# A change to a kernel

A Trainium2 kernel in raw Bass. Each change is traced through the code before it is run; then its result is given, and at the end why.

## The inputs

From the reference program:

~~~python
D_MODEL = 1024
BATCH = 1
SEQ = 1024
DEPTH = 1
HEAD_DIM = 64
POOL_WINDOWS = (2, 4, 8, 16)
POOL_GROUP_DIM = D_MODEL // 16
POOL_DIM = len(POOL_WINDOWS) * POOL_GROUP_DIM
ATTN_GROUPS = ((128, 1), (512, 4), (2048, 16))
N_ATTN_HEADS = (D_MODEL - POOL_DIM) // HEAD_DIM
HEADS_PER_GROUP = N_ATTN_HEADS // len(ATTN_GROUPS)
ATTN_DIM = N_ATTN_HEADS * HEAD_DIM
D_MIX = POOL_DIM + ATTN_DIM
D_IN = POOL_DIM + 3 * ATTN_DIM
D_FF = 64 * int(math.ceil(8 * D_MODEL / (3 * 64)))
RMS_EPS = 1e-6
kernel_name = "hymba_pool_dilated_alibi_macaron"
_drawn_inputs = setup_inputs
def setup_inputs(seed: int = 0) -> dict:
    key = jax.random.key(seed)
    ks = jax.random.split(key, 20)
    f32 = jnp.float32
    def nrm(k, shape, fan_in):
        return jax.random.normal(k, shape, f32) * (fan_in ** -0.5)
    def gain(k, n):
        return 1.0 + 0.02 * jax.random.normal(k, (DEPTH, n), f32)
    return {
        "x": jax.random.normal(ks[0], (BATCH, SEQ, D_MODEL), f32),
        "g_ffn1_pre": gain(ks[1], D_MODEL),
        "w1_gate": nrm(ks[2], (DEPTH, D_MODEL, D_FF), D_MODEL),
        "w1_up": nrm(ks[3], (DEPTH, D_MODEL, D_FF), D_MODEL),
        "w1_down": nrm(ks[4], (DEPTH, D_FF, D_MODEL), D_FF),
        "g_ffn1_post": gain(ks[5], D_MODEL),
        "g_mix_pre": gain(ks[6], D_MODEL),
        "w_in": nrm(ks[7], (DEPTH, D_MODEL, D_IN), D_MODEL),
        "w_pool_lin": nrm(ks[8], (DEPTH, len(POOL_WINDOWS), POOL_GROUP_DIM, POOL_GROUP_DIM), POOL_GROUP_DIM),
        "pool_scale": gain(ks[9], POOL_DIM),
        "w_out": nrm(ks[10], (DEPTH, D_MIX, D_MODEL), D_MIX),
        "g_mix_post": gain(ks[11], D_MODEL),
        "g_ffn2_pre": gain(ks[12], D_MODEL),
        "w2_gate": nrm(ks[13], (DEPTH, D_MODEL, D_FF), D_MODEL),
        "w2_up": nrm(ks[14], (DEPTH, D_MODEL, D_FF), D_MODEL),
        "w2_down": nrm(ks[15], (DEPTH, D_FF, D_MODEL), D_FF),
        "g_ffn2_post": gain(ks[16], D_MODEL),
    }
def setup_inputs(seed=0):
    import zlib
    import numpy as np
    out = dict(_drawn_inputs(seed))
    spreads = {}
    factors = {'g_ffn1_pre': 3.802,
     'g_ffn1_post': 5.631,
     'g_mix_pre': 3.698,
     'pool_scale': 12.003,
     'g_mix_post': 11.96,
     'g_ffn2_pre': 20.5,
     'g_ffn2_post': 36.563}
    for name, (base, spread) in spreads.items():
        noise = np.random.default_rng([zlib.crc32(name.encode()), seed]).standard_normal(out[name].shape)
        drawn = base * np.exp(spread * noise) if base else spread * noise
        out[name] = __import__('jax').numpy.asarray(drawn.astype(out[name].dtype))
    for name, factor in factors.items():
        out[name] = (out[name] * factor).astype(out[name].dtype)
    return out
~~~

## The kernel

This version passes the check below. Parts that the changes do not touch are left out, as marked.

~~~python
from contextlib import ExitStack
import numpy as np
import concourse.bass as bass
from concourse import mybir
F32 = mybir.dt.float32
F32R = mybir.dt.float32r
ALU = mybir.AluOpType
ACT = mybir.ActivationFunctionType
AX = mybir.AxisListType
P = 128
SEQ, D = 1024, 1024
HALF = SEQ // 2
HT = HALF // P
DT = D // P
# ... lines 15 to 18 left out
HEAD = 64
NGROUP, HPG = 3, 4
POOL_DIM = D // 4
POOL_WINDOWS = (2, 4, 8, 16)
DILATION = (1, 4, 16)
N_HEADS = NGROUP * HPG
SIDE = 64
RMS_EPS = 1e-6
QK_SCALE = HEAD ** -0.5
MASKED = 1e30
NT = SEQ // P
NTILES = NGROUP * NT
PAD = max(POOL_WINDOWS) // 2
# ... lines 32 to 34 left out
RAW_SLOTS, SPLIT_SLOTS = 4, 2
# ... lines 36 to 38 left out
IN_UNITS = (POOL_DIM + 3 * N_HEADS * HEAD) // P
OUT_UNITS = DT
# ... lines 41 to 45 left out
IN_U0 = [_starts[4], _starts[5]]
OUT_U0 = _starts[6]
# ... lines 48 to 53 left out
LO_CREDIT, USED_CREDIT, H_CREDIT, Z_CREDIT = RAW_SLOTS, SPLIT_SLOTS, 2, 2
ACC_ORDER = (2, 3, 0, 1)
_groups = [2 + 6 * a + 2 * g + e for g in range(NGROUP) for a in range(3) for e in range(2)]
IN_COLS = [_groups + [0, 1], [0, 1] + _groups]
STEPS = NTILES + 3
SCHEDULE = {
# ... lines 60 to 67 left out
    (13, "mid"): [("step", 9)], (13, "end"): [("step", 10)],
    (14, "mid"): [("v", 8)], (14, "end"): [("v", 9)],
    (15, "mid"): [("v", 10)], (15, "end"): [("v", 11), ("step", 11)],
    (16, "mid"): [("step", 12)], (16, "end"): [("step", 13)],
    (17, "mid"): [("step", 14)], (17, "end"): [("step", 15)],
# ... lines 73 to 86 stand in the diff
    u = u0 + k
    if isinstance(t, int):
        t, u = 0, u + BLOCK * t
    tails = sum(1 for v in TAIL_UNITS if v <= u and v % RAW_SLOTS == u % RAW_SLOTS)
# ... lines 91 to 107 left out
def layer_program(nc, io, out, xs1, xs2):
    ctx = ExitStack()
    with ctx:
        def sb(name, shape, dt=F32):
            return ctx.enter_context(nc.sbuf_tensor(name, shape, dt))
        def sem(name):
            return ctx.enter_context(nc.semaphore(name))
        raw = sb("raw", [P, RAW_SLOTS, D])
        w_hi = sb("w_hi", [P, SPLIT_SLOTS, D], F32R)
        w_lo = sb("w_lo", [P, SPLIT_SLOTS, D], F32R)
        with ExitStack() as first:
            y = first.enter_context(nc.sbuf_tensor("y", [P, HT, D], F32))
        with ExitStack() as second:
            u_pad = second.enter_context(nc.sbuf_tensor("u_pad", [P, 2, PAD + SEQ], F32))
            probsT = second.enter_context(nc.sbuf_tensor("probsT", [P, 2, 2, HPG * P], F32))
        sb("region_y", [P, 2 * (PAD + SEQ) + 2 * SEQ])
        with ExitStack() as first:
            x_tile = first.enter_context(nc.sbuf_tensor("x_tile", [P, D], F32))
            xn = first.enter_context(nc.sbuf_tensor("xn", [P, D], F32))
        with ExitStack() as second:
            probs = second.enter_context(nc.sbuf_tensor("probs", [P, 2, HPG, 2 * P], F32))
        sb("region_x", [P, 2 * D])
        with ExitStack() as first:
            g_post = first.enter_context(nc.sbuf_tensor("g_post", [P, D], F32))
            g_pre = first.enter_context(nc.sbuf_tensor("g_pre", [P, D], F32))
        with ExitStack() as second:
            wins = [second.enter_context(nc.sbuf_tensor(f"win{n}", [P, PAD + SEQ], F32)) for n in (0, 1)]
# ... lines 135 to 138 left out
        pool_scale = sb("pool_scale", [P, 2])
        neg_half = sb("neg_half", [P, 1])
        ss1, ms1, r1, ss2, ms2, r2 = (sb(n, [P, HT]) for n in ("ss1", "ms1", "r1", "ss2", "ms2", "r2"))
# ... lines 142 to 144 left out
        nat = sb("nat", [P, 2, NGROUP, NT * HPG])
        m_all = sb("m_all", [P, NT * HPG])
        den_sum = sb("den_sum", [P, NT * HPG])
        with ExitStack() as first:
            x_hi, x_lo = [None, None], [None, None]
            for n in (0, 1):
                x_hi[n] = first.enter_context(nc.sbuf_tensor(f"x_hi{n}", [P, DT, HALF], F32R))
                x_lo[n] = first.enter_context(nc.sbuf_tensor(f"x_lo{n}", [P, DT, HALF], F32R))
        with ExitStack() as second:
# ... lines 154 to 159 stand in the diff
            hs_hi = first.enter_context(nc.sbuf_tensor("hs_hi", [P, SPLIT_SLOTS, HALF], F32R))
            hs_lo = first.enter_context(nc.sbuf_tensor("hs_lo", [P, SPLIT_SLOTS, HALF], F32R))
            sil = first.enter_context(nc.sbuf_tensor("sil", [P, 2, HALF], F32))
            y_b = first.enter_context(nc.sbuf_tensor("y_b", [P, HT, D], F32))
        with ExitStack() as second:
            qk = second.enter_context(nc.sbuf_tensor("qk", [P, 12, SEQ], F32))
            vT = second.enter_context(nc.sbuf_tensor("vT", [P, 6, SEQ], F32))
        with ExitStack() as third:
            mixT = third.enter_context(nc.sbuf_tensor("mixT", [P, DT, SEQ], F32))
# ... lines 169 to 172 left out
        ps = ctx.enter_context(nc.psum_tensor("ps", [P, 8, 512], F32))
        junk = ps[:, 6:8, :].rearrange("p a b -> p (a b)")
        w_loaded = [sem(f"w_loaded{n}") for n in range(RAW_SLOTS)]
        hi_done = sem("hi_done")
        lo_done = sem("lo_done")
        used = sem("used")
# ... lines 179 to 197 left out
        x_in = sem("x_in")
        xnew_done = sem("xnew_done")
        x_out = sem("x_out")
        sq2_done = sem("sq2_done")
# ... lines 202 to 208 left out
        tr_done = sem("tr_done")
        tr_act = sem("tr_act")
# ... lines 211 to 213 left out
        smax_done = sem("smax_done")
        exp_done = sem("exp_done")
        pT_done = sem("pT_done")
        pT_act = sem("pT_act")
        pT_dve = sem("pT_dve")
        pv_done = sem("pv_done")
        o_done = sem("o_done")
        stat_step = sem("stat_step")
# ... lines 222 to 231 stand in the diff
                eng.wait_ge(s, n)
        x_in_dram = io["x"]
        JOBS = [
# ... lines 235 to 246 stand in the diff
        def copy_v(copy, b):
            bank = ps[:, TR_BANK[b], :]
            if 4 <= b < 8:
                c = b - 4
                n = 2 if c < 3 else 1
                copy(b, v_mid[:, 2 * c:2 * c + n, :].rearrange("p a b -> p (a b)"), bank[:, 0:n * HPG * HEAD])
            else:
# ... lines 254 to 260 stand in the diff
            copy(b, *own_half(rows_[:, g - 1, 0, :], ps[0:HPG, TR_BANK[b], :], g, c))
        def copy_o(copy, b):
            g, w, c = (b - TR_O) // 4, (b - TR_O) // 2 % 2, (b - TR_O) % 2
            copy(b, natural(mixT[:, 2 + 2 * g + w, :], g, c), as_permuted(ps[:, TR_BANK[b], :], g))
# ... lines 265 to 270 stand in the diff
            o = o_all[:, g * NT:(g + 1) * NT, :].rearrange("p n (h e) -> p (n h) e", e=HEAD)
            c = coef[:, g * NT * HPG:(g + 1) * NT * HPG].rearrange("p (a o) -> p a o", o=1)
            return eng.tensor_tensor(o, o, c.to_broadcast([P, NT * HPG, HEAD]), ALU.mult)
        block = ctx.enter_context(nc.Block())
        @block.sync
        def _(sp):
            def load(u0, t, k, dst_cols, src):
                sp.wait_ge(lo_done, t * BLOCK + (u0 + k - RAW_SLOTS + 1 + LO_CREDIT))
                slot = (u0 + k) % RAW_SLOTS
                for cols, s in zip(dst_cols, src):
                    sp.dma_start(cols(raw[:, slot, :]), s).then_inc(w_loaded[slot], 16)
# ... lines 282 to 285 left out
            def gate_up(p, u0):
# ... lines 287 to 289 left out
                first = 1 if u0 == 0 else 0
# ... lines 291 to 328 left out
            for p in (2, 3):
                gate_up(2, GU_U0[p])
                rows(io["w2_down"], DOWN_U0[p], DOWN_UNITS, TAIL)
            for i in range(HT):
                sp.wait_ge(*((last_pool, 1) if i == 1 else (last_dve, (1, 0, 2, 3)[i])))
                sp.dma_start(out[HALF + i * P:HALF + (i + 1) * P, :], y[:, i, :]).then_inc(last_out, 16)
            sp.wait_ge(last_out, 16 * HT)
# ... lines 336 to 342 stand in the diff
                w = act.activation(w_hi[:, s, :], raw[:, (u0 + k) % RAW_SLOTS, :], ACT.Copy)
# ... lines 344 to 350 stand in the diff
                    act.wait_ge(y_act, job["need"])
                    act.wait_ge(y_dve, job["need"])
                else:
                    act.wait_ge(y_act, job["y0"] + i + 1)
                    act.wait_ge(y_dve, job["y0"] + i + 1)
                if "Q0" not in job:
                    act.wait_ge(z_done, i + job["P0"])
                act.activation(junk, job["y"][:, bass.ds(i, 1), :].rearrange("p a b -> p (a b)"), ACT.Square,
                               accum_out=ss1[:, 0:1]).then_inc(sq1_done, 1)
            def sq2(i, job, junk=junk, c=0):
                if c == 0:
# ... lines 362 to 372 stand in the diff
                    a = act.activation(x_hi[job["half"]][at], src, ACT.Copy)
                a.then_inc(xhi_done, 1)
            def silu(u0, t, k, f0, j_par, rows_in=slice(0, P), rows_out=slice(0, P)):
                act.wait_ge(used, t * BLOCK + (u0 + k + 1 + USED_CREDIT))
                act.wait_ge(h_done, t * 2 + (f0 + k // 2 - 1 + H_CREDIT))
                act.activation(sil[rows_out, j_par, :], ps[rows_in, 2 * j_par, :], ACT.Silu).then_inc(sil_done, 1)
            def gate_up(p, side=None):
# ... lines 380 to 395 left out
                T = FT // 2
# ... lines 397 to 420 left out
            def project_in(hf, side):
                u0 = IN_U0[hf]
                for l in range(IN_UNITS):
# ... lines 424 to 445 left out
                    else:
                        g, a, e = (col - 2) // 2 % 3, (col - 2) // 6, col % 2
                        if a == 0:
                            scale = QK_SCALE
                        dst = vT[:, 2 * g + e, :] if a == 2 else qk[:, 6 * a + 2 * g + e, :]
                        dst, src = own_half(dst, src, g, hf)
# ... lines 452 to 454 left out
            def tr_copy(b, dst, src):
                act.wait_ge(tr_done, b + 1)
                act.activation(dst, src, ACT.Copy).then_inc(tr_act, 1)
            def exps(n):
                act.wait_ge(smax_done, n + 1)
                nk = P if n >= 2 * NT else 2 * P
                for h in range(HPG):
                    a = act.activation(probs[:, n % 2, h, 0:nk], probs[:, n % 2, h, 0:nk], ACT.Exp,
                                       bias=m_neg[:, n * HPG + h:n * HPG + h + 1],
                                       accum_out=den[:, n * HPG + h:n * HPG + h + 1])
                a.then_inc(exp_done, 1)
            def items(todo):
                for what, n in todo:
                    if what == "step":
                        if 0 <= n - 2 < 2 * NT:
                            act.wait_ge(pT_done, n - 1)
# ... lines 471 to 514 stand in the diff
                        if n == base + 1:
                            sq2(i, JOBS[4], junk_sb)
                        if n == base + 3:
                            x_hi_part(i, JOBS[4], 6)
            def last_tiles():
                for i in range(HT):
                    if i < HT - 1:
                        act.wait_ge(y_fin, FIN0_FFN[3] + i + 1)
                    else:
                        act.wait_ge(used, UNITS + USED_CREDIT)
                    if i >= 2:
                        act.wait_ge(sq1_done, JOBS[6]["P0"] + HT + i - 1)
                    act.activation((g_pre, xn)[i % 2][:, :], ps[:, 2 * i:2 * i + 2, :].rearrange("p a b -> p (a b)"),
                                   ACT.Square, accum_out=ss1[:, i:i + 1]).then_inc(sq1_done, 1)
            for i in range(HT):
                bank = i % 2 * 2
# ... lines 531 to 550 left out
            act.wait_ge(xlo_done, JOBS[5]["Q0"])
            gate_up(2, JOBS[5])
            down(2, GU_U0[3])
            gate_up(3, JOBS[6])
            down(3, None)
            last_tiles()
        @block.vector
# ... lines 558 to 589 stand in the diff
                for at, src in x_parts(i, job, bank):
                    a = dve.tensor_tensor(x_lo[job["half"]][at], src, x_hi[job["half"]][at].bitcast(F32), ALU.subtract)
                a.then_inc(xlo_done, 1)
            def times_up(u0, t, k, f0, j_par, dst, rows=slice(0, P), bank=None):
                dve.wait_ge(used, t * BLOCK + (u0 + k + 1 + USED_CREDIT))
                dve.wait_ge(sil_done, t * 2 + (f0 + k // 2 + 1))
                dve.tensor_tensor(dst, ps[rows, 2 * j_par + 1 if bank is None else bank, :], sil[rows, j_par, :],
                                  ALU.mult).then_inc(h_done, 1)
            def gate_up(p, side):
                u0, f0 = GU_U0[p], NFT * p
                def blk(t, side):
                    for k in range(BLOCK):
                        split(u0, t, k + 2)
                        if k % 2 == 1:
                            dst = h_all[:, bass.ds(t * 2 + k // 2, 1), :].rearrange("p a b -> p (a b)")
# ... lines 605 to 616 left out
                T = FT // 2
# ... lines 618 to 667 left out
            def maxima(n):
# ... lines 669 to 679 left out
                dve.tensor_reduce(m_neg[:, n * HPG:(n + 1) * HPG], probs[:, n % 2, :, 0:nk], AX.X, ALU.max,
                                  negate=True).then_inc(smax_done, 1)
            def items(todo):
                for what, n in todo:
                    if what == "step":
                        if 0 <= n - 2 < NTILES:
                            dve.wait_ge(pT_done, n - 1)
                            c = 1 if n - 2 < 2 * NT else 0
                            dve.tensor_copy(probsT[:, n % 2, c, :], ps[:, 4 + c, :]).then_inc(pT_dve, 1)
                        if 0 <= n - 3 < NTILES:
                            dve.wait_ge(pv_done, n - 2)
# ... lines 691 to 702 stand in the diff
                    ins.then_inc(stat_step, 1)
                def all_steps():
                    dve.wait_ge(stat_step, steps[0])
                step(dve.tensor_copy(nat[:, 0, 0, :], m_neg[:, 0:NT * HPG]))
                dve.wait_ge(exp_done, NT)
                step(dve.tensor_copy(nat[:, 1, 0, :], den[:, 0:NT * HPG]))
                dve.wait_ge(tr_done, TR_NAT + 1)
                back = ps[:, TR_BANK[TR_NAT], 0:4 * NT * HPG].rearrange("p (g s n) -> p g s n", g=2, s=2)
                for t in (0, 1):
                    a = dve.tensor_copy(nat[:, t, 1:3, :], back[:, :, t, :])
                    step(a) if t == 0 else a.then_inc(tr_dve, 1)
# ... lines 714 to 716 left out
                all_steps()
                step(dve.tensor_tensor(m_all[:, :], m_all[:, :], nat[:, 0, 2, :], ALU.min))
                all_steps()
                def each(ap):
# ... lines 721 to 726 stand in the diff
                step(dve.tensor_tensor(den_sum[:, :], nat[:, 1, 0, :], nat[:, 1, 1, :], ALU.add))
                all_steps()
                step(dve.tensor_tensor(den_sum[:, :], den_sum[:, :], nat[:, 1, 2, :], ALU.add))
                all_steps()
                step(dve.reciprocal(m_all[:, :], den_sum[:, :]))
                all_steps()
                dve.tensor_tensor(nat[:, 0, :, :], nat[:, 0, :, :], each(m_all[:, :]), ALU.mult).then_inc(coef_done, 1)
                dve.wait_ge(coef_done, 1)
                dve.tensor_copy(coef[:, 0:NT * HPG], nat[:, 0, 0, :]).then_inc(coef_done, 1)
                for b in range(TR_ROWS, TR_COEF):
# ... lines 737 to 767 stand in the diff
            def last_tiles():
                dve.wait_ge(x_last_in, 16)
                for i in range(HT):
                    dve.wait_ge(z_done, JOBS[6]["P0"] + HT + i + 1)
# ... lines 772 to 774 left out
                    if i != 1:
                        dve.wait_ge(last_scaled, i + 1)
                        dve.tensor_tensor(y[:, i, :], y[:, i, :], y_b[:, i, :], ALU.add).then_inc(last_dve, 1)
            dve.wait_ge(g_in, 16)
            first = JOBS[0]
# ... lines 780 to 804 left out
        def _(pool):
# ... lines 806 to 808 left out
            def rstd(ss, ms, r, ms_done, n, half, c=0):
                f = 4.0 if half else 1.0
                c = slice(c, c + 1)
                pool.tensor_scalar(ms[:, c], ss[:, c], f / D, f * RMS_EPS, ALU.mult, ALU.add).then_inc(ms_done, 1)
                pool.wait_ge(ms_done, n + 1)
                return pool.tensor_tensor(r[:, c], ms[:, c], neg_half[:, :], ALU.pow)
            def tile(i, job):
# ... lines 816 to 834 stand in the diff
                    pool.dma_start(g_post[:, :], io[post].to_broadcast([P, D])).then_inc(g_in, 16)
                if pre:
                    pool.dma_start(g_pre[:, :], io[pre].to_broadcast([P, D])).then_inc(g_in, 16)
            def job(n):
                pool.wait_ge(g_in, G_COUNT[n])
                for i in range(HT):
                    tile(i, JOBS[n])
            def pooling():
                n = [0]
                def step(ins):
# ... lines 845 to 850 left out
                for tt in range(2):
                    src, dst = u_pad[:, tt, :], wins[0][:, :]
                    for lvl in range(2 * tt + 2):
# ... lines 854 to 857 left out
                        if lvl >= 2 * tt:
                            rows = slice(lvl % 2 * HEAD, (lvl % 2 + 1) * HEAD)
# ... lines 860 to 865 left out
                        src, dst = dst, wins[(lvl + 1) % 2][:, :]
                assert n[0] == POOL_STEPS
            def pool_weights():
# ... lines 869 to 871 left out
                for n in range(len(POOL_WINDOWS)):
                    a = (n % 2) * HEAD
                    pool.dma_start(sel_w[a:a + HEAD, n // 2, a:a + HEAD], io["w_pool_lin"][n]).then_inc(w_pool_in, 16)
            gains(None, "g_ffn1_pre")
            for i in range(HT):
                pool.wait_ge(sq2_done, i + 1)
                rstd(ss2, ms2, r2, ms2_done, i, False, i).then_inc(r2_done, 1)
            pool.wait_ge(xn_done, HT)
            for n in (1, 2, 3):
                if n == 2:
                    gains("g_ffn1_post", "g_mix_pre")
                job(n)
            pool_weights()
# ... lines 885 to 899 stand in the diff
            for i in range(HT):
                n = JOBS[6]["P0"] + HT + i
                pool.wait_ge(sq1_done, n + 1)
                rstd(ss1, ms1, r1, ms1_done, n, True, i).then_inc(z_done, 1)
                if i == 2:
                    pool.wait_ge(x_last_in, 16)
                    pool.wait_ge(last_scaled, 2)
                    pool.tensor_tensor(y[:, 1, :], y[:, 1, :], y_b[:, 1, :], ALU.add).then_inc(last_pool, 1)
        @block.tensor
        def _(pe):
            pe.sem_inc(used, USED_CREDIT)
# ... lines 911 to 913 left out
            def weights_by_x(u0, t, k, half, bank, mid=()):
                s = split_ready(u0, t, k)
                hi = w_hi[:, s, :].rearrange("p (a f) -> p a f", a=DT)
                lo = w_lo[:, s, :].rearrange("p (a f) -> p a f", a=DT)
                for a in range(DT):
# ... lines 919 to 922 left out
                    mm = pe.matmul(ps[:, bank, :], lo[:, a, :], x_hi[half][:, a, :], start=False, stop=(a == DT - 1))
                mm.then_inc(used, 1)
            def transposes(i, job, bank=4, src=xn, earlier=1):
                n = i + job["Q0"]
                pe.wait_ge(xn_done, n + 1)
                wait(pe, xlo_done, n + 1 - earlier)
                for a in range(DT):
                    mm = pe.transpose(ps[:, bank + a // 4, a % 4 * P:(a % 4 + 1) * P], src[:, a * P:(a + 1) * P],
                                      ident[:, :])
                mm.then_inc(xT_done, 1)
# ... lines 933 to 935 left out
            def gate_up(p, half, side, d):
# ... lines 937 to 947 left out
                pe.wait_ge(xlo_done, side["Q0"] if "Q0" in side else 24)
                with pe.Fori(0, HT) as t:
                    for k in range(BLOCK):
                        unit(t, k, side)
                with pe.Fori(HT, FT // 2) as t:
                    for k in range(BLOCK):
# ... lines 954 to 971 stand in the diff
            def down(p):
                u0 = DOWN_U0[p]
                def left(i):
                    if i == 0:
# ... lines 976 to 981 left out
                T = DOWN_UNITS // BLOCK
# ... lines 983 to 1006 left out
            def tr_bank(b):
                before = [a for a in range(b) if TR_BANK[a] == TR_BANK[b]]
                if before:
                    tr_copied(pe, before[-1])
                return TR_BANK[b]
# ... lines 1012 to 1058 left out
            def turn(n):
# ... lines 1060 to 1069 left out
                for c in range(len(vs)):
                    for h in range(HPG):
                        mm = pe.transpose(ps[:, 4 + c, h * P:(h + 1) * P], probs[:, n % 2, h, c * P:(c + 1) * P],
                                          ident[:, :])
                mm.then_inc(pT_done, 1)
            def values(n):
                vs = window(n)[1]
                pe.wait_ge(pT_dve, n + 1)
                pe.wait_ge(pT_act, min(n + 1, 2 * NT))
                tr_copied(pe, (7, 11, 15)[n // NT])
                tr_copied(pe, (6, 10, 14)[n // NT])
                if n >= 1:
                    pe.wait_ge(o_done, n)
                for h in range(HPG):
                    for c, v in enumerate(vs):
                        o = h * HEAD
                        mm = pe.matmul(ps[:, 6, o:o + HEAD], probsT[:, n % 2, c, h * P:(h + 1) * P],
# ... lines 1087 to 1096 stand in the diff
                    mm = pe.transpose(ps[0:HPG, bank, T * P:(T + 1) * P], (m_neg, den)[s][:, n:n + HPG], ident[:, :])
                mm.then_inc(tr_done, 1)
            def items(todo):
                for what, n in todo:
                    if what == "v":
# ... lines 1102 to 1129 stand in the diff
                            n = ((g * 2 + s) * NT + j) * HPG
# ... lines 1131 to 1140 stand in the diff
                    mm.then_inc(tr_done, 1)
                for b in range(TR_ROWS, TR_COEF):
                    tr_copied(pe, b)
                bank = tr_bank(TR_COEF)
                for g in range(2):
                    for T in range(NT):
                        n = (g * NT + T) * HPG
# ... lines 1148 to 1179 stand in the diff
            gate_up(0, 0, JOBS[1], None)
            down(0)
            gate_up(1, 1, JOBS[2], Y0_FFN[0])
# ... lines 1183 to 1189 stand in the diff
            gate_up(3, 1, JOBS[6], Y0_FFN[2])
            down(3)
def constants():
    q, k2, k1 = np.arange(P)[:, None], np.arange(2 * P)[None, :], np.arange(P)[None, :]
    parts = []
# ... lines 1195 to 1199 left out
    for lvl, w in enumerate(POOL_WINDOWS):
        rows, tt = slice(lvl % 2 * HEAD, (lvl % 2 + 1) * HEAD), lvl // 2
# ... lines 1202 to 1222 left out
    xs1 = nc.dram_tensor("xs1_dram", (SEQ, D), F32).ap()
    xs2 = nc.dram_tensor("xs2_dram", (SEQ, D), F32).ap()
# ... lines 1225 to 1227 left out
~~~

## The check

Each version is built for the chip and then run in the instruction-level simulator with its race detector on. The run must end, and the outputs must be finite and agree with the reference within bounds. A version can fail by a data race, a semaphore race, a deadlock, NaN or inf, wrong values, a read of memory that it has not written, or a refusal by the build. The simulator fills memory that was never written with NaN and refuses most reads of bytes that still belong to an earlier tile.

## Change 1, to the kernel above

~~~diff
--- before.py
+++ after.py
@@ -73,14 +73,16 @@
     (18, "end"): [("step", 16)],
     (19, "mid"): [("step", 17)], (19, "end"): [("step", 18)],
 }
-AFTER_IN = [("v", 12), ("v", 13), ("v", 14), ("v", 15), ("step", 19), ("step", 20), ("stat", 16), ("step", 21),
-            ("stat", 17), ("step", 22), ("stat", 18), ("step", 23), ("stat", 19)]\
-    + [("step", m) for m in range(24, STEPS)]
-TR_STAT1, TR_STAT2, TR_NAT, TR_ROWS, TR_COEF, TR_O, TR_END = 16, 20, 24, 25, 29, 30, 42
-TR_BANK = [4 + b % 4 for b in range(8)] + [7] * 4 + [7, 0, 1, 7] + [7] * 4 + [0, 1, 2, 3] + [0] + [1, 2, 3, 0] + [1]\
-    + [(2, 3, 0, 1)[b % 4] for b in range(12)]
-TR_ON_ACT = [b % 2 == 0 for b in range(TR_NAT)] + [False] + [True, False, True, False] + [False]\
-    + [b % 2 == 0 for b in range(12)]
+AFTER_IN = [("v", 12), ("v", 13), ("v", 14), ("v", 15), ("step", 19), ("stat", 16), ("step", 20), ("stat", 17),
+            ("stat", 18), ("step", 21), ("stat", 19), ("pool", 20), ("step", 22), ("pool", 21), ("step", 23),
+            ("pool", 22), ("step", 24), ("pool", 23), ("stat", 24), ("stat", 25), ("stat", 26), ("stat", 27),
+            ("step", 25), ("nat", 28), ("out", 0), ("step", 26)]
+OUT_AFTER = [[2, 3], [4], [5]]
+TR_STAT1, TR_POOL, TR_STAT2, TR_NAT, TR_ROWS, TR_COEF, TR_O, TR_END = 16, 20, 24, 28, 29, 33, 34, 46
+TR_BANK = [4 + b % 4 for b in range(8)] + [7] * 4 + [7, 0, 1, 7] + [7] * 8 + [0, 1, 2, 3] + [7] + [6, 7, 6, 7] + [6]\
+    + [7, 6] * 6
+TR_ON_ACT = [b % 2 == 0 for b in range(TR_POOL)] + [True] * 4 + [b % 2 == 0 for b in range(TR_STAT2, TR_NAT)]\
+    + [False] + [True, False, True, False] + [False] + [b % 2 == 0 for b in range(TR_O, TR_END)]
 def s_banks(n):
     return 0 if n >= 19 and n % 2 else 2
 def loaded_count(u0, t, k):
@@ -154,6 +156,9 @@
             v_nat = second.enter_context(nc.sbuf_tensor("v_nat", [P, NGROUP, NT, HPG * HEAD], F32))
             v_mid = second.enter_context(nc.sbuf_tensor("v_mid", [P, NT - 1, HPG * HEAD], F32))
             sel_w = second.enter_context(nc.sbuf_tensor("sel_w", [P, 2, P], F32))
+            x_rows = second.enter_context(nc.sbuf_tensor("x_rows", [P, HT, D], F32))
+            xn_out = second.enter_context(nc.sbuf_tensor("xn_out", [P, D], F32))
+            hs_out = [second.enter_context(nc.sbuf_tensor(n, [P, SPLIT_SLOTS, 3 * P], F32R)) for n in ("mhi", "mlo")]
         sb("region1", [P, 2 * 2 * DT * HALF])
         with ExitStack() as first:
             h_all = first.enter_context(nc.sbuf_tensor("h_all", [P, NFT, HALF], F32))
@@ -222,10 +227,7 @@
         stat_exp = sem("stat_exp")
         coef_done = sem("coef_done")
         scaled = sem("scaled")
-        scaled_dve = sem("scaled_dve")
         pool_step = sem("pool_step")
-        pool_lin = sem("pool_lin")
-        mix_pool = sem("mix_pool")
         zeroed = sem("zeroed")
         def wait(eng, s, n):
             if not isinstance(n, int) or n > 0:
@@ -235,12 +237,12 @@
             dict(half=0, y=y, Q0=0), dict(half=1, y=y, Q0=4),
             dict(half=0, y=y, src=x_in_dram, dst=xs1, y0=0, need=4, P0=0, Q0=8),
             dict(half=1, y=y, src=x_in_dram, dst=xs1, y0=4, need=8, P0=4, Q0=12),
-            dict(half=0, y=y, src=xs1, dst=xs2, y0=8, P0=8, Q0=16),
+            dict(half=0, y=y, src=xs1, dst=xs2, y0=8, P0=8, Q0=16, rows=x_rows, xn=xn_out),
             dict(half=1, y=y_b, src=xs1, dst=xs2, y0=12, need=16, P0=12, Q0=20),
             dict(half=0, y=y, src=xs2, dst=out, y0=16, need=20, P0=16),
         ]
         G_COUNT = [16, 16, 48, 48, 80, 80, 96]
-        OUT_SIDE = {8: 0, 11: 1, 14: 2, 17: 3}
+        OUT_SIDE = {7: 0, 10: 1, 13: 2, 16: 3}
         def tr_copied(eng, b):
             on_act = TR_ON_ACT[b]
             eng.wait_ge(tr_act if on_act else tr_dve, sum(1 for a in TR_ON_ACT[:b + 1] if a == on_act))
@@ -254,7 +256,7 @@
                 g, c = (0, b) if b < 4 else ((b - 4) // 4, b % 4)
                 copy(b, v_nat[:, g, 2 * c:2 * c + 2, :].rearrange("p a b -> p (a b)"), bank)
         def copy_stat(copy, b):
-            g, s, c = 1 + (b - TR_STAT1) // 4, b // 2 % 2, b % 2
+            g, s, c = 1 if b < TR_POOL else 2, b // 2 % 2, b % 2
             copy(b, natural(rows_[:, g - 1, s, :], g, c), as_permuted(ps[0:HPG, TR_BANK[b], :], g))
         def copy_coef_rows(copy, b):
             g, c = 1 + (b - TR_ROWS) // 2, (b - TR_ROWS) % 2
@@ -265,6 +267,12 @@
         def x_parts(i, job, bank):
             return [((slice(None), slice(4 * b, 4 * b + 4), bass.ds(i * P, P)),
                      ps[:, bank + b, :].rearrange("p (a c) -> p a c", a=4)) for b in (0, 1)]
+        def x_at(i, job):
+            if "rows" in job:
+                return job["rows"][:, i, :]
+            if "src" in job:
+                return x_tile[:, :]
+            return y[:, bass.ds(i, 1), :].rearrange("p a b -> p (a b)")
         def mix_y(i):
             return (y, y_b)[i // HT][:, i % HT, :]
         def scale_out(eng, g):
@@ -336,7 +344,7 @@
         @block.scalar
         def _(act):
             act.sem_inc(z_evac, Z_CREDIT)
-            def split(u0, t, k, src=None, ready=None):
+            def split(u0, t, k, src=None, ready=None, dst=hs_hi):
                 s = (u0 + k) % SPLIT_SLOTS
                 act.wait_ge(w_loaded[(u0 + k) % RAW_SLOTS], loaded_count(u0, t, k))
                 act.wait_ge(used, t * BLOCK + (u0 + k - SPLIT_SLOTS + 1 + USED_CREDIT))
@@ -344,7 +352,7 @@
                 if src is not None:
                     if ready is not None:
                         act.wait_ge(*ready)
-                    w = act.activation(hs_hi[:, s, 0:src.shape[-1]], src, ACT.Copy)
+                    w = act.activation(dst[:, s, 0:src.shape[-1]], src, ACT.Copy)
                 w.then_inc(hi_done, 1)
             def sq1(i, job, junk=junk):
                 if "need" in job:
@@ -362,11 +370,9 @@
                     wait(act, ms2_done, i + job["Q0"])
                 if "src" in job:
                     act.wait_ge(xnew_done, i + job["P0"] + 1)
-                    src = x_tile[:, :]
                 else:
                     act.wait_ge(y_in[i] if job["half"] == 0 else y_half1_in, 16)
-                    src = y[:, bass.ds(i, 1), :].rearrange("p a b -> p (a b)")
-                act.activation(junk, src, ACT.Square, accum_out=ss2[:, c:c + 1]).then_inc(sq2_done, 1)
+                act.activation(junk, x_at(i, job), ACT.Square, accum_out=ss2[:, c:c + 1]).then_inc(sq2_done, 1)
             def x_hi_part(i, job, bank=4):
                 act.wait_ge(xT_done, i + job["Q0"] + 1)
                 for at, src in x_parts(i, job, bank):
@@ -471,44 +477,45 @@
                             act.activation(probsT[:, n % 2, 0, :], ps[:, 4, :], ACT.Copy).then_inc(pT_act, 1)
                         if n < NTILES:
                             exps(n)
-                    elif TR_ON_ACT[n]:
+                    elif what == "out":
+                        out_split(n)
+                    elif what == "pool":
+                        tt, c = (n - TR_POOL) // 2, n % 2
+                        act.wait_ge(tr_done, n + 1)
+                        act.activation(mixT[:, tt, c * HALF:(c + 1) * HALF], ps[:, TR_BANK[n], :], ACT.Copy,
+                                       scale=pool_scale[:, tt:tt + 1]).then_inc(tr_act, 1)
+                    elif what != "nat" and TR_ON_ACT[n]:
                         (copy_v if what == "v" else copy_stat)(tr_copy, n)
             def joint_softmax():
-                for b in range(TR_STAT2, TR_NAT):
-                    if TR_ON_ACT[b]:
-                        copy_stat(tr_copy, b)
-                act.wait_ge(pool_lin, 1)
-                for tt in range(2):
-                    for n in range(2):
-                        a = act.activation(mixT[:, tt, n * HALF:(n + 1) * HALF], ps[:, 4 + 2 * tt + n, :], ACT.Copy,
-                                           scale=pool_scale[:, tt:tt + 1])
-                a.then_inc(mix_pool, 1)
+                out_split(1)
                 act.wait_ge(stat_step, STAT_EXP)
                 e = nat[:, 0, :, :].rearrange("p g n -> p (g n)")
                 act.activation(e, e, ACT.Exp).then_inc(stat_exp, 1)
                 for b in range(TR_ROWS, TR_COEF):
                     if TR_ON_ACT[b]:
                         copy_coef_rows(tr_copy, b)
-                for b in range(TR_O, TR_END):
-                    if TR_ON_ACT[b]:
-                        copy_o(tr_copy, b)
+                for g in range(NGROUP):
+                    for b in range(TR_O + 4 * g, TR_O + 4 * g + 4):
+                        if TR_ON_ACT[b]:
+                            copy_o(tr_copy, b)
+                    for n in OUT_AFTER[g]:
+                        out_split(n)
             def out_split(n):
                 if n < 3 * OUT_UNITS:
                     tiles = OUT_TILES[n // OUT_UNITS]
-                    split(OUT_U0, 0, n, mixT[:, n % OUT_UNITS, tiles[0] * P:(tiles[-1] + 1) * P])
+                    if 2 <= n < OUT_UNITS and n % 2 == 0:
+                        tr_copied(act, TR_O + 4 * (n // 2 - 1) + 3)
+                    split(OUT_U0, 0, n, mixT[:, n % OUT_UNITS, tiles[0] * P:(tiles[-1] + 1) * P], dst=hs_out[0])
                 else:
                     split(OUT_U0, 0, n)
             def project_out():
-                tr_copied(act, TR_END - 2)
-                tr_copied(act, TR_END - 1)
-                out_split(0)
-                out_split(1)
                 for n in range(3 * OUT_UNITS):
                     p = n // OUT_UNITS
                     if n % OUT_UNITS == OUT_UNITS - 1:
                         evac_y(8 + 3 * p, FIN0_OUT[p], [mix_y(i)[:, 0:512] for i in OUT_TILES[p]], OUT_TILES[p],
                                OUT_U0 + n)
-                    out_split(n + 2)
+                    if n + 2 > OUT_AFTER[-1][-1]:
+                        out_split(n + 2)
                     for base, i in OUT_SIDE.items():
                         if n == base:
                             sq1(i, JOBS[4], junk_sb)
@@ -558,32 +565,30 @@
         def _(dve):
             dve.sem_inc(lo_done, LO_CREDIT)
             dve.sem_inc(h_done, H_CREDIT)
-            def split(u0, t, k, src=None):
+            def split(u0, t, k, src=None, parts=(hs_hi, hs_lo)):
                 s = (u0 + k) % SPLIT_SLOTS
                 dve.wait_ge(hi_done, t * BLOCK + (u0 + k + 1))
                 w = dve.tensor_tensor(w_lo[:, s, :], raw[:, (u0 + k) % RAW_SLOTS, :], w_hi[:, s, :].bitcast(F32),
                                       ALU.subtract)
                 if src is not None:
                     n = src.shape[-1]
-                    w = dve.tensor_tensor(hs_lo[:, s, 0:n], src, hs_hi[:, s, 0:n].bitcast(F32), ALU.subtract)
+                    w = dve.tensor_tensor(parts[1][:, s, 0:n], src, parts[0][:, s, 0:n].bitcast(F32), ALU.subtract)
                 w.then_inc(lo_done, 1)
             def x_new(i, job):
                 n = i + job["P0"]
                 dve.wait_ge(z_done, n + 1)
-                dve.wait_ge(x_in, n * 16 + 16)
-                dve.scalar_tensor_tensor(out=x_tile[:, :], in0=job["y"][:, bass.ds(i, 1), :].rearrange("p a b -> p (a b)"),
-                                         scalar=r1[:, 0:1], in1=x_tile[:, :], op0=ALU.mult, op1=ALU.add)\
+                dve.wait_ge(x_in, 16 * (job["P0"] + HT) if "rows" in job else n * 16 + 16)
+                x = x_at(i, job)
+                dve.scalar_tensor_tensor(out=x, in0=job["y"][:, bass.ds(i, 1), :].rearrange("p a b -> p (a b)"),
+                                         scalar=r1[:, 0:1], in1=x, op0=ALU.mult, op1=ALU.add)\
                    .then_inc(xnew_done, 1)
-            def x_norm(i, job, dst=xn, c=0):
+            def x_norm(i, job, dst=None, c=0):
                 n = i + job["Q0"]
                 dve.wait_ge(r2_done, n + 1)
-                if dst is xn:
+                if dst is None:
+                    dst = job.get("xn", xn)[:, :]
                     dve.wait_ge(xT_done, n)
-                if "src" in job:
-                    src = x_tile[:, :]
-                else:
-                    src = y[:, bass.ds(i, 1), :].rearrange("p a b -> p (a b)")
-                dve.scalar_tensor_tensor(out=dst[:, :], in0=src, scalar=r2[:, c:c + 1], in1=g_pre[:, :],
+                dve.scalar_tensor_tensor(out=dst, in0=x_at(i, job), scalar=r2[:, c:c + 1], in1=g_pre[:, :],
                                          op0=ALU.mult, op1=ALU.mult).then_inc(xn_done, 1)
             def x_lo_part(i, job, bank=4):
                 dve.wait_ge(xhi_done, i + job["Q0"] + 1)
@@ -691,12 +696,11 @@
                             dve.tensor_copy(o_all[:, n - 3, :], ps[:, 6, 0:HPG * HEAD]).then_inc(o_done, 1)
                         if n < NTILES:
                             maxima(n)
-                    elif not TR_ON_ACT[n]:
+                    elif what == "out":
+                        out_split(n)
+                    elif what != "nat" and not TR_ON_ACT[n]:
                         (copy_v if what == "v" else copy_stat)(tr_copy, n)
             def joint_softmax():
-                for b in range(TR_STAT2, TR_NAT):
-                    if not TR_ON_ACT[b]:
-                        copy_stat(tr_copy, b)
                 steps = [0]
                 def step(ins):
                     steps[0] += 1
@@ -721,6 +725,7 @@
                     return ap.rearrange("p (o n) -> p o n", o=1).to_broadcast([P, NGROUP, NT * HPG])
                 step(dve.tensor_tensor(nat[:, 0, :, :], each(m_all[:, :]), nat[:, 0, :, :], ALU.subtract))
                 assert steps[0] == STAT_EXP
+                out_split(1)
                 dve.wait_ge(stat_exp, 1)
                 step(dve.tensor_tensor(nat[:, 1, :, :], nat[:, 1, :, :], nat[:, 0, :, :], ALU.mult))
                 all_steps()
@@ -737,31 +742,30 @@
                     if not TR_ON_ACT[b]:
                         copy_coef_rows(tr_copy, b)
                 tr_copy(TR_COEF, coef[:, NT * HPG:], ps[:, TR_BANK[TR_COEF], 0:2 * NT * HPG])
-                tr_copied(dve, TR_COEF)
-                scale_out(dve, 1).then_inc(scaled_dve, 1)
-                scale_out(dve, 2).then_inc(scaled_dve, 1)
-                for b in range(TR_O, TR_END):
-                    if not TR_ON_ACT[b]:
-                        copy_o(tr_copy, b)
+                for g in range(NGROUP):
+                    for b in range(TR_O + 4 * g, TR_O + 4 * g + 4):
+                        if not TR_ON_ACT[b]:
+                            copy_o(tr_copy, b)
+                    for n in OUT_AFTER[g]:
+                        out_split(n)
             def out_split(n):
                 if n < 3 * OUT_UNITS:
                     tiles = OUT_TILES[n // OUT_UNITS]
-                    split(OUT_U0, 0, n, mixT[:, n % OUT_UNITS, tiles[0] * P:(tiles[-1] + 1) * P])
+                    split(OUT_U0, 0, n, mixT[:, n % OUT_UNITS, tiles[0] * P:(tiles[-1] + 1) * P], hs_out)
                 else:
                     split(OUT_U0, 0, n)
             def project_out():
-                out_split(0)
-                out_split(1)
                 dve.wait_ge(g_in, G_COUNT[4])
                 for n in range(3 * OUT_UNITS):
                     p = n // OUT_UNITS
                     if n % OUT_UNITS == OUT_UNITS - 1:
                         evac_y(FIN0_OUT[p], [mix_y(i)[:, 512:1024] for i in OUT_TILES[p]], OUT_U0 + n)
-                    out_split(n + 2)
+                    if n + 2 > OUT_AFTER[-1][-1]:
+                        out_split(n + 2)
                     for base, i in OUT_SIDE.items():
-                        if n == base:
+                        if n == base + 1:
                             x_new(i, JOBS[4])
-                        if n == base + 1:
+                        if n == base + 2:
                             x_norm(i, JOBS[4])
                         if n == base + 3:
                             x_lo_part(i, JOBS[4], 6)
@@ -816,19 +820,20 @@
                 if "src" in job:
                     n = i + job["P0"]
                     row = bass.ds(i * P + job["half"] * HALF, P)
-                    pool.dma_start(x_tile[:, :], job["src"][row, :]).then_inc(x_in, 16)
+                    if "rows" not in job:
+                        pool.dma_start(x_tile[:, :], job["src"][row, :]).then_inc(x_in, 16)
                     pool.wait_ge(sq1_done, n + 1)
                     rstd(ss1, ms1, r1, ms1_done, n, job["y0"] in Y0_FFN)
                     yt = job["y"][:, i, :]
                     pool.tensor_tensor(yt, yt, g_post[:, :], ALU.mult).then_inc(z_done, 1)
                     pool.wait_ge(xnew_done, n + 1)
-                    pool.dma_start(job["dst"][row, :], x_tile[:, :]).then_inc(x_out, 16)
+                    pool.dma_start(job["dst"][row, :], x_at(i, job)).then_inc(x_out, 16)
                 if "Q0" in job:
                     q = i + job["Q0"]
                     pool.wait_ge(sq2_done, q + 1)
                     rstd(ss2, ms2, r2, ms2_done, q, False).then_inc(r2_done, 1)
                     pool.wait_ge(xn_done, q + 1)
-                if "src" in job:
+                if "src" in job and "rows" not in job:
                     pool.wait_ge(x_out, n * 16 + 16)
             def gains(post, pre):
                 if post:
@@ -885,15 +890,21 @@
             pool.wait_ge(const_in, 3 * 16)
             pooling()
             gains("g_mix_post", "g_ffn2_pre")
+            pool.wait_ge(used, IN_U0[1] + IN_UNITS + USED_CREDIT)
+            for i in range(HT):
+                pool.dma_start(x_rows[:, i, :], xs1[i * P:(i + 1) * P, :]).then_inc(x_in, 16)
             pool.wait_ge(coef_done, 2)
             scale_out(pool, 0).then_inc(scaled, 1)
             tr_copied(pool, TR_COEF)
+            scale_out(pool, 1).then_inc(scaled, 1)
+            scale_out(pool, 2).then_inc(scaled, 1)
             pool.memset(h_all[:, FT, :], 0.0).then_inc(zeroed, 1)
             pool.wait_ge(zeroed, 4)
             pool.memset(neg_half[:, :], -0.5).then_inc(zeroed, 1)
             pool.wait_ge(zeroed, 5)
-            for n in (4, 5):
-                job(n)
+            job(4)
+            pool.wait_ge(x_out, 16 * 3 * HT)
+            job(5)
             gains("g_ffn2_post", None)
             pool.dma_start(y_b[:, :, :], xs2[HALF:SEQ, :].rearrange("(i p) d -> p i d", p=P)).then_inc(x_last_in, 16)
             job(6)
@@ -954,18 +965,18 @@
                         unit(t, k)
                 for k in range(3):
                     unit(FT // 2, k)
-            def accumulate(u0, t, k, first, last, tiles=ACC_ORDER, rows=slice(0, P), after=None):
+            def accumulate(u0, t, k, first, last, tiles=ACC_ORDER, after=None, h=(hs_hi, hs_lo)):
                 s = split_ready(u0, t, k)
                 tiles = sorted(tiles) if last else tiles
                 for i in tiles:
                     if after is not None:
                         after(i)
-                    hi, lo = hs_hi[rows, s, i * P:(i + 1) * P], hs_lo[rows, s, i * P:(i + 1) * P]
+                    hi, lo = (part[:, s, i * P:(i + 1) * P] for part in h)
                     for n in (0, 1):
                         acc, cols = ps[:, 2 * i + n, :], slice(n * 512, (n + 1) * 512)
-                        pe.matmul(acc, hi, w_hi[rows, s, cols], start=first, stop=False)
-                        pe.matmul(acc, hi, w_lo[rows, s, cols], start=False, stop=False)
-                        mm = pe.matmul(acc, lo, w_hi[rows, s, cols], start=False, stop=last)
+                        pe.matmul(acc, hi, w_hi[:, s, cols], start=first, stop=False)
+                        pe.matmul(acc, hi, w_lo[:, s, cols], start=False, stop=False)
+                        mm = pe.matmul(acc, lo, w_hi[:, s, cols], start=False, stop=last)
                     if last and i != tiles[-1]:
                         mm.then_inc(y_fin, 1)
                 mm.then_inc(used, 1)
@@ -1087,10 +1098,10 @@
                                        v[:, h * HEAD:(h + 1) * HEAD], start=(c == 0), stop=(c == len(vs) - 1))
                 mm.then_inc(pv_done, 1)
             def turn_stat(b):
-                g, s, c = 1 + (b - TR_STAT1) // 4, b // 2 % 2, b % 2
+                g, s, c = 1 if b < TR_POOL else 2, b // 2 % 2, b % 2
                 pe.wait_ge(exp_done, (g + 1) * NT)
                 if b >= TR_STAT2:
-                    pe.wait_ge(o_done, NTILES)
+                    pe.wait_ge(smax_done, NTILES)
                 bank = tr_bank(b)
                 for T in range(4):
                     n = (g * NT + 4 * c + T) * HPG
@@ -1102,28 +1113,28 @@
                         turn_v(n)
                     elif what == "stat":
                         turn_stat(n)
-                    else:
+                    elif what == "pool":
+                        pool_linear(n)
+                    elif what == "nat":
+                        turn_back(n)
+                    elif what == "step":
                         if 0 <= n - 2 < NTILES:
                             turn(n - 2)
                         if 0 <= n - 3 < NTILES:
                             values(n - 3)
                         if n < NTILES:
                             scores(n)
-            def joint_softmax():
-                for b in range(TR_STAT2, TR_NAT):
-                    turn_stat(b)
+            def pool_linear(b):
                 pe.wait_ge(pool_step, POOL_STEPS)
                 pe.wait_ge(w_pool_in, 16 * len(POOL_WINDOWS))
-                tr_copied(pe, 18)
-                tr_copied(pe, 19)
-                for tt in range(2):
-                    for n in range(2):
-                        mm = pe.matmul(ps[:, 4 + 2 * tt + n, :], sel_w[:, tt, :],
-                                       u_pad[:, tt, PAD + n * HALF:PAD + (n + 1) * HALF], start=True, stop=True)
-                mm.then_inc(pool_lin, 1)
-                for b in range(TR_STAT2, TR_NAT):
-                    tr_copied(pe, b)
-                bank = tr_bank(TR_NAT)
+                tt, c = (b - TR_POOL) // 2, b % 2
+                bank = tr_bank(b)
+                pe.matmul(ps[:, bank, :], sel_w[:, tt, :], u_pad[:, tt, PAD + c * HALF:PAD + (c + 1) * HALF],
+                          start=True, stop=True).then_inc(tr_done, 1)
+            def turn_back(b):
+                for a in range(TR_STAT2, TR_NAT):
+                    tr_copied(pe, a)
+                bank = tr_bank(b)
                 for g in range(2):
                     for s in range(2):
                         for j in range(NT):
@@ -1131,10 +1142,13 @@
                             mm = pe.transpose(ps[:, bank, n:n + HPG], rows_[:, g, s, j * P:(j + 1) * P],
                                               ident[0:HPG, 0:HPG])
                 mm.then_inc(tr_done, 1)
+            def turn_coefficients():
                 pe.wait_ge(coef_done, 1)
                 for b in range(TR_ROWS, TR_COEF):
                     g, c = 1 + (b - TR_ROWS) // 2, (b - TR_ROWS) % 2
                     bank = tr_bank(b)
+                    if b == TR_ROWS:
+                        pe.wait_ge(o_done, NTILES)
                     for j in range(4):
                         n = (4 * c + j) * HPG
                         mm = pe.transpose(ps[0:HPG, bank, j * P:(j + 1) * P], nat[:, 0, g, n:n + HPG], ident[:, :])
@@ -1148,32 +1162,33 @@
                         mm = pe.transpose(ps[:, bank, n:n + HPG], rows_[:, g, 0, T * P:(T + 1) * P],
                                           ident[0:HPG, 0:HPG])
                 mm.then_inc(tr_done, 1)
-                for b in range(TR_O, TR_END):
-                    g, w, c = (b - TR_O) // 4, (b - TR_O) // 2 % 2, (b - TR_O) % 2
-                    if (b - TR_O) % 4 == 0:
-                        if g == 0:
-                            pe.wait_ge(scaled, 1)
-                        else:
-                            pe.wait_ge(scaled_dve, g)
+            def turn_outputs(g):
+                pe.wait_ge(scaled, g + 1)
+                for b in range(TR_O + 4 * g, TR_O + 4 * g + 4):
+                    w, c = (b - TR_O) // 2 % 2, (b - TR_O) % 2
                     bank = tr_bank(b)
                     for T in range(4):
                         mm = pe.transpose(ps[:, bank, T * P:(T + 1) * P],
                                           o_all[:, g * NT + 4 * c + T, w * P:(w + 1) * P], ident[:, :])
                     mm.then_inc(tr_done, 1)
             def project_out():
-                for b in range(TR_END - 4, TR_END):
-                    tr_copied(pe, b)
+                pe.wait_ge(pT_act, 2 * NT)
+                pe.wait_ge(pT_dve, NTILES)
                 for n in range(3 * OUT_UNITS):
+                    if n == 1:
+                        turn_coefficients()
+                    if 1 <= n <= NGROUP:
+                        turn_outputs(n - 1)
+                    for base, i in OUT_SIDE.items():
+                        if n == base + 4:
+                            transposes(i, JOBS[4], 6, xn_out)
                     p, l = n // OUT_UNITS, n % OUT_UNITS
-                    for base, i in OUT_SIDE.items():
-                        if n == base + 3:
-                            transposes(i, JOBS[4], 6)
                     def left(i):
                         if p > 0:
                             y_banks_free(8 + 3 * (p - 1), 2 * i)
                             y_banks_free(8 + 3 * (p - 1), 2 * i + 1)
                     accumulate(OUT_U0, 0, n, l == 0, l == OUT_UNITS - 1, range(len(OUT_TILES[p])),
-                               after=left if l == 0 else None)
+                               after=left if l == 0 else None, h=hs_out)
             pe.wait_ge(ident_in, 16)
             for i in range(HT):
                 transposes(i, JOBS[0], 4 + i % 2 * 2, y_b[:, i, :], earlier=2)
@@ -1183,7 +1198,6 @@
             down(1)
             project_in(JOBS[3], Y0_FFN[1])
             project_in_and_attend()
-            joint_softmax()
             project_out()
             gate_up(2, 0, JOBS[5], Y0_LAST_OUT)
             down(2)
~~~

### Trace

1. The hunks in order.
- Schedule tables: steps and stats reordered, "pool", "nat" and "out" items added, TR_* renumbered, TR_BANK and TR_ON_ACT rewritten.
- region1: x_rows, xn_out, mhi and mlo added.
- Semaphores scaled_dve, pool_lin and mix_pool removed.
- JOBS[4] gains rows and xn, and OUT_SIDE moves one unit earlier.
- copy_stat: new g. x_at is added.
- ACT: split takes dst, sq2 uses x_at, pool copies move into items, out_split interleaves with copy_o.
- DVE: the same interleave, x_new and x_norm moved, scale_out removed.
- Pool: x_rows prefetch, all three scale_out calls, an x_out wait before job 5.
- PE: accumulate takes h, turn_stat waits smax_done, pool_linear, turn_back, turn_coefficients and turn_outputs are separated, transposes read xn_out.

2. Space. v_nat 24576 + v_mid 7168 + sel_w 1024 = 32768 bytes. The new tensors add 16384 + 4096 + 2 × 3072 = 26624. The total is 59392, and region1 reserves 65536. It fits.
x_rows lies on x_hi1; xn_out, mhi and mlo lie on x_lo1.

3. Are x_hi1 and x_lo1 free? The prefetch follows `pool.wait_ge(used, IN_U0[1] + IN_UNITS + USED_CREDIT)`, so every projection unit is done. ("out", 0) waits only used ≥ OUT_U0+1, which leaves one unit open. ACT has by then passed tr_done waits for transposes that PE issued after that unit, and the Trainium skill says matmuls complete in program order. That orders mhi, and hi_done orders mlo.
At the far end, job 5 rewrites x_hi1. `pool.wait_ge(x_out, 16 * 3 * HT)` is 192, twelve stores, which covers the four from x_rows.

4. DMA counts. x_in stands at 8 × 16 = 128 after jobs 2 and 3, and four prefetches make 192. x_new waits 16 × (8+4) = 192, the full total. Job 5's first wait is 12 × 16 + 16 = 208. No partial count is used.

5. Tables. TR_BANK: 8+4+4+8+4+1+4+1+12 = 46. TR_ON_ACT: 20+4+4+1+4+1+12 = 46. Stats 16..19 give g=1, s=0,0,1,1; stats 24..27 give g=2 with the same s. Pools 20..23 give tt=0,0,1,1. PE, ACT and DVE walk one list in order, so tr_done reaches b+1 in order.

6. PSUM. Stats 24..27 use banks 0..3 after smax_done = 24, so all scores are read. turn_back waits for their four copies. Accumulators use banks 0..5; pT_act 16 and pT_dve 24 free banks 4 and 5. Row 29 takes bank 6 after o_done 24, and row 30 takes bank 7 after copy 28. Later transposes stay in banks 6 and 7, so no start flag touches an open sum. transposes(0, JOBS[4], 6, xn_out) at n=11 waits xn_done 17, which follows sq2 on ACT and x_norm on DVE, both after the last copy_o.

7. mixT overlay. Taking mixT at the start of its region, as printed, blocks 0 and 1 cover group 0's queries, whose scores ended at step 7, before pool 20. Blocks 2..7 are written after all scores. hs_out avoids hs_hi, which lies on the last key block.

8. Deadlock in the interleave? PE order: unit 0; coefficients, outputs(0), unit 1; outputs(1), unit 2; outputs(2), unit 3. ACT order: split 1, exp, rows, copies 34 and 36, splits 2 and 3, copies 38 and 40, split 4, copies 42 and 44, split 5. Split 3 needs unit 1, which needs only split 1 and outputs(0). Split 4 needs unit 2; split 5 needs unit 3. project_out skips n=0..3 and issues split 6 at n=4. No cycle.

9. Side work. Base 7: sq1 at 7, x_new and sq2 at 8, x_norm at 9, x_hi_part and x_lo_part at 10, PE transposes before unit 11. ACT at n=10 issues split 12 after unit 10, then waits on xT_done; PE needs only xn_done from n=9. Base 16 ends at PE n=20, below 24. Tile 3 is evacuated at n=15, before sq1 at 16. The definition of junk_sb is left out, so its overlay cannot be judged.

10. Scaling. Pool scales group 0 after coef_done 2, then waits TR_COEF for groups 1 and 2. turn_outputs(g) waits scaled g+1. The operands are SBUF only, legal for Pool.

11. Which copies order the reads of mixT on ACT? ACT writes some blocks and reads them back in out_split. The earlier version waited `tr_copied(act, TR_END - 2)`, ACT's own last copy, before its first split. The new guard is `tr_copied(act, TR_O + 4 * (n // 2 - 1) + 3)`, only for even n, and that index is odd, so it counts DVE copies.
- Splits 0 and 1: pool copies 20..23 all sit in bank 7. PE waited for each before the next, and for 23 before turn_back. ACT's tr_done wait for stat 26 alone does not imply 23, since 24..26 use banks 0..2.

12. Correction of the last item. PE's pool 21 waits copy 20, so tr_done for 21 seen by ACT proves copy 20. Split 0 reads only block 0, columns 0:384, which copy 20 wrote. It is ordered. Split 1 reads block 1 from copy 22, proved by tr_done for 23. Both close.

13. Splits 2 and 3.
- Split 2 reads block 2, columns 0:384, from copy 34 on ACT. It waits for DVE copy 37, whose transpose PE issued after 36; 36 shares bank 7 with 34 and so waited for 34. Ordered.
- Split 3 reads block 3, columns 0:384. Copy 36 on ACT (g=0, w=1, c=0) wrote them. n=3 is odd, so it makes no tr_copied call. Its waits are w_loaded, and used for unit 1. PE issued unit 1 after outputs(0), where bank 7 last waited for 34 and bank 6 for 35. Copy 36 is first awaited by transpose 38, after unit 1. Its raw load depends on an older lo_done. No chain reaches copy 36.
ACT therefore reads what it wrote with only queue order between. Three activations lie between, the write of block 3 and its read. The Trainium skill warns that same-engine read-after-write is not safe without a semaphore; for VectorE it measured one intervening op as enough, and for ScalarE it reports a stale accumulator output.

14. The other splits. Block 4: 38 is proved by 40, 39 by 41. Block 5: 40 and 41 are proved by transposes 42 and 43, before unit 3. Block 6: the guard waits copy 45, and 44's transpose proves 42. Block 7: split 7 waits for unit 5, whose split follows copy 44 on ACT. Only block 3 is open.

15. Weighing. Space, counts, banks and wait cycles close. The open place is ACT's read of mixT block 3 after copy 36. The passing code waits on its own semaphores for such reads (y_act in sq1, all_steps, coef_done), which suggests that the detector demands one. The forecast is a data race there; the values would probably be right, so if queue order satisfies the detector the version passes.

Verdict before the run: it fails with a data race (chance of passing: 48 in 100).

### Result

The version failed with a data race.

~~~text
RaceCondition: Single-core race (core 0)
READ(mixT) without proper synchronization with prior op WRITE(mixT) which is Activation instruction #499, but this READ is only synchronized with Activation instructions through #498.
Prior Instruction I-1646 : ACT Activation wait:S[tr_done]>=37 out=[dt.float32@mixT_set+3072:[[8192, 128], [1, 512]]] in=[dt.float32@ps_set+3584:[[4096, 128], [1, 512]], 0, 1, 0] func=ActivationFunctionType.Copy  update:S[tr_act]++1
Current Instruction I-1655 : ACT Activation out=[dt.float32r@mhi_set+384:[[768, 128], [1, 384]]] in=[dt.float32@mixT_set+3072:[[8192, 128], [1, 384]], 0, 1, 0] func=ActivationFunctionType.Copy  update:S[hi_done]++1
~~~

## Trying a fix

Step 13 found this. The write, tr_done>=37, is copy 36; mixT_set+3072 is block 3; mhi_set+384 is slot 1, hence split 3. ACT #499 lies past the proven #498. Odd splits need tr_copied on ACT's copy, index +2; the same expression makes splits 5 and 7 explicit.

~~~diff
--- before.py
+++ after.py
@@ -504,6 +504,6 @@
                 if n < 3 * OUT_UNITS:
                     tiles = OUT_TILES[n // OUT_UNITS]
-                    if 2 <= n < OUT_UNITS and n % 2 == 0:
-                        tr_copied(act, TR_O + 4 * (n // 2 - 1) + 3)
+                    if 2 <= n < OUT_UNITS:
+                        tr_copied(act, TR_O + 4 * (n // 2 - 1) + 3 - n % 2)
                     split(OUT_U0, 0, n, mixT[:, n % OUT_UNITS, tiles[0] * P:(tiles[-1] + 1) * P], dst=hs_out[0])
                 else:
~~~

Split 3 now waits for copy 36, splits 5 and 7 for copies 40 and 44. Each copy already stands before its split on ACT, so no wait cycle arises, and even splits keep copies 37, 41 and 45. DVE inherits the order through hi_done. No space or count changes. The remaining risk is a second fault hidden behind this one, in the x_rows, xn_out or bank reuse, or in an overlay whose lines are left out. Chance of passing: 77 in 100.

The patched version passed the check.

The run confirms that a wait on copy 36 before split 3 removes the reported race, and no second fault shows; the patched version was not run on a chip. The patch cures the fault with a real completion wait. Copies 40 and 44 were already ordered before splits 5 and 7, as step 14 argues, so those two waits only make that explicit. The interleave of copies and splits stays, and the printed code shows no other place to mend.

## Why change 1 failed

The deciding rule comes from the message: ACT's queue order does not order a read after ACT's own write, so a wait, directly or through a chain of waits, or an explicit drain has to cover that write. In the kernel before the change, `tr_copied(act, TR_END - 2)` waited for ACT's last copy before the first split. Chip harm is unclear: the Trainium skill warns about same-engine read-after-write, but its ScalarE measurement is an accumulator output used as the next `scale`, whereas here three activations lie between.

The trace in hindsight. Step 13 decided it, by naming the copy, the block, the split and the missing wait. Step 11 had already seen that the guard's odd index counts DVE copies. Step 9 left `junk_sb` open; its use also stands in the patched version, so the pass settles that doubt for the simulator. Step 9 also places tile 3 at n=15 through the left-out `OUT_TILES`. Step 15 hedged on whether the detector accepts queue order between ACT instructions; the result settles that it does not. Its remark that the values would probably be right was not tested.

To carry over. When a single wait before a phase is replaced by waits interleaved with the copies, check for each read that waits, direct or through a chain, cover every write of the bytes that it reads, the reading engine's own copies included. Evaluate the guard's index and condition for each n, odd ones too.
